# A change to a kernel

A Trainium2 kernel in Tile for eight cores. Each change is traced through the code before it is run; then its result is given, and at the end why.

## The inputs

From the reference program:

~~~python
D_MODEL = 2048
BATCH = 1
SEQ = 256
DEPTH = 1
MEM_LEN = 256
D_FF = 256 * math.ceil(8 * D_MODEL / 3 / 256)
BRANCH_WIDTH = D_MODEL // 2
N_BRANCH = 3
CONV_WIDTH = BRANCH_WIDTH
CONV_K = 3
NSA_HEAD_DIM = 64
NSA_HEADS = BRANCH_WIDTH // NSA_HEAD_DIM
NSA_GROUPS = 4
NSA_HPG = NSA_HEADS // NSA_GROUPS
NSA_KV = NSA_GROUPS * NSA_HEAD_DIM
CMP_LEN = 32
CMP_STRIDE = 16
CMP_HIDDEN = 4 * NSA_HEAD_DIM
SLC_LEN = 64
SLC_TOP = 16
WIN = 512
Q_BLOCK = 128
MEM_HEADS = 4
MEM_HEAD_DIM = BRANCH_WIDTH // MEM_HEADS
EPS = 1e-6
NEG_INF = -1e30
FORCE_SCORE = 1e9
IN_SPLITS = (CONV_WIDTH, CONV_WIDTH, CONV_WIDTH,
             NSA_HEADS * NSA_HEAD_DIM,
             6 * NSA_KV,
             3 * NSA_HEADS,
             MEM_HEADS * MEM_HEAD_DIM,
             N_BRANCH * D_MODEL)
D_IN = sum(IN_SPLITS)
kernel_name = 'hybrid_conv_nsa_mem_macaron'
~~~

The reference program's inputs, by name, type and shape, before any split over the cores:

~~~text
x: bfloat16 [1, 256, 2048]
mem: bfloat16 [1, 256, 2048]
ffn1_norm: bfloat16 [1, 2048]
ffn1_w_gate: bfloat16 [1, 2048, 5632]
ffn1_w_up: bfloat16 [1, 2048, 5632]
ffn1_w_down: bfloat16 [1, 5632, 2048]
mix_norm: bfloat16 [1, 2048]
mem_norm: bfloat16 [1, 2048]
w_in: bfloat16 [1, 2048, 12848]
conv_w: bfloat16 [1, 3, 1024]
nsa_q_norm: bfloat16 [1, 64]
nsa_kc_norm: bfloat16 [1, 64]
nsa_ks_norm: bfloat16 [1, 64]
nsa_kw_norm: bfloat16 [1, 64]
cmp_pe_k: bfloat16 [1, 32, 64]
cmp_w1_k: bfloat16 [1, 2048, 256]
cmp_w2_k: bfloat16 [1, 256, 64]
cmp_pe_v: bfloat16 [1, 32, 64]
cmp_w1_v: bfloat16 [1, 2048, 256]
cmp_w2_v: bfloat16 [1, 256, 64]
w_mem_kv: bfloat16 [1, 2048, 2048]
mem_q_norm: bfloat16 [1, 256]
mem_k_norm: bfloat16 [1, 256]
w_branch: bfloat16 [1, 3, 1024, 2048]
w_o: bfloat16 [1, 2048, 2048]
ffn2_norm: bfloat16 [1, 2048]
ffn2_w_gate: bfloat16 [1, 2048, 5632]
ffn2_w_up: bfloat16 [1, 2048, 5632]
ffn2_w_down: bfloat16 [1, 5632, 2048]
~~~

## The kernel

This version passes the check below. Parts that the changes do not touch are left out, as marked.

~~~python
import concourse.bass as bass
from concourse import mybir
BF = mybir.dt.bfloat16
F16 = mybir.dt.float16
F32 = mybir.dt.float32
A = mybir.AluOpType
AF = mybir.ActivationFunctionType
AX = mybir.AxisListType
GROUPS = [list(range(8))]
ALL = ("core_a", "core_b", "hbm")
EPS = 1e-6
NEG = -1e30
DEPTH = 3
HS = 1.0 / 16.0
KORD = list(range(0, 16, 2)) + list(range(1, 16, 2))
def input_shard_spec():
    c2 = (None, None, ALL)
    return {
        "ffn1_w_gate": c2,
        "ffn1_w_up": c2,
        "ffn1_w_down": (None, ALL, None),
        "ffn2_w_gate": c2,
# ... lines 23 to 33 left out
def kernel(tc, ins, outs):
    nc = tc.nc
    pe, ve, se, gp, sy = nc.tensor, nc.vector, nc.scalar, nc.gpsimd, nc.sync
    out = outs[0]
    from contextlib import ExitStack
    with ExitStack() as st:
# ... lines 40 to 45 left out
        def S(shape, dt, tag, pool=p1):
            return pool.tile(shape, dt, name=tag, tag=tag)
        def ACC(shape, dt=F32):
            return pa.tile(shape, dt, name="acc", tag="acc")
        def TP(shape, dt=F32):
            return pt.tile(shape, dt, name="tp", tag="tp")
        class Carve:
            def __init__(self, t, off=0):
                self.t, self.off = t, off
# ... lines 55 to 70 left out
        def wait_on(i, on):
            tc.add_manual_dep(i.ins, on.ins.name, mybir.DependencyInfo(mybir.DependencyClass.Sync, mybir.DependencyReason.DATA),
                              reason="stream order")
        def issue(dst, src, depth=DEPTH, after=None):
            i = sy.dma_start(out=dst, in_=src)
            if after is not None:
                wait_on(i, after)
            if len(loads) >= depth:
                wait_on(i, loads[-depth])
            loads.append(i)
        pending = []
        def load(dst, src, depth=DEPTH):
            pending.append((dst, src, depth))
        def flow(n, after=None):
            for j in range(min(n, len(pending))):
                dst, src, depth = pending.pop(0)
                issue(dst, src, depth, after if j == 0 else None)
# ... lines 88 to 96 left out
        V_MEM, V_MIX, V_F2, V_CONV, V_Q, V_KC, V_KS, V_KW, V_MQ, V_MK = 16, 32, 34, 36, 39, 40, 41, 42, 43, 45
        pid = nc.partition_id()
        grp = pid // 2
        hf = pid % 2
        def load_gu(tile_, gate, up, n0):
            for parts, n in ((((gate, 0, 352, 0), (up, 0, 352, 768)), n0), (((gate, 352, 704, 352),), 8), (((up, 352, 640, 1120),), 8),
                             (((up, 640, 704, 704),), 16)):
                for k in range(0, 16, n):
                    for w, c0, c1, o in parts:
                        load(tile_[:, k:k + n, o:o + c1 - c0],
                             w[0, k * 128:(k + n) * 128, c0:c1].rearrange("(k p) f -> p k f", p=128), 4 if n < 8 else DEPTH)
# ... lines 108 to 123 left out
        win = ins["w_in"][0, :, :].rearrange("(k p) f -> p k f", p=128)
# ... lines 125 to 138 left out
        def warm(n):
            ps = TP([128, 512])
            for _ in range(n):
                pe.matmul(ps[:], wz[:, 0:128], wz[:], start=True, stop=True)
        warm(11)
        id32 = S([128, 128], F32, "id32")
        gp.memset(id32[:], 0.0)
        gp.affine_select(out=id32[:], in_=id32[:], compare_op=A.not_equal, fill=1.0, base=0,
                         pattern=[[-1, 128]], channel_multiplier=1)
        mhalf = S([128, 8], F32, "mhalf")
        gp.memset(mhalf[:], -0.5)
        phalf = S([128, 8], F32, "phalf")
        gp.memset(phalf[:], 0.5)
        idb = S([128, 128], BF, "idb")
        id16 = S([128, 128], F16, "id16")
        ve.tensor_copy(idb[:], id32[:])
        ve.tensor_copy(id16[:], id32[:])
        id8 = S([128, 128], BF, "id8")
        ve.tensor_scalar_mul(id8[:], id32[:], 2.0 * HS)
# ... lines 158 to 165 left out
        def rpow(dst, src, n, half=mhalf):
            gp.tensor_tensor(dst, src, half[0:src.shape[0], 0:n], op=A.pow)
        def ms_of(ss, n, dim, tag):
            m = S([ss.shape[0], n], F32, tag)
            ve.tensor_scalar(m[:], ss, 1.0 / dim, EPS, op0=A.mult, op1=A.add)
            return m
        def sumsq(src, jk, eng, acc):
            if eng is se:
                se.activation(jk, src, AF.Square, accum_out=acc)
            else:
                ve.scalar_tensor_tensor(jk, src, 1.0, src, op0=A.mult, op1=A.mult, accum_out=acc)
        def prep_a(src, dst, tag):
            ss = S([128, 2, 3], F32, tag + "ss")
            ve.memset(ss[:], 0.0)
            jk = dst[:, :, :].rearrange("p k t -> p (k t)")
            for a, c0, c1, eng, i in ((0, 0, 1024, se, 0), (0, 1024, 2048, ve, 1), (1, 0, 1024, se, 0), (1, 1024, 1536, ve, 1), (1, 1536, 2048, se, 2)):
                sumsq(src[:, a, c0:c1], jk[:, a * 2048 + c0:a * 2048 + c1], eng, ss[:, a, i:i + 1])
            s2 = S([128, 2], F32, tag + "s2")
            ve.tensor_reduce(s2[:], ss[:], axis=AX.X, op=A.add)
            m = ms_of(s2[:], 2, 2048, tag + "ms")
            r = S([128, 2], F32, tag + "r")
            rpow(r[:], m[:], 2)
            return m, r
        def prep_d(r, tag):
            dg = S([128, 2, 128], F16, tag + "dg")
            for a in range(2):
                ve.tensor_scalar_mul(dg[:, a, :], id32[:], r[:, a:a + 1])
            return dg
        def prep_b(src, g, dst, dg, ks):
            for k in ks:
                ps = TP([128, 256])
                for a in range(2):
                    pe.matmul(ps[:, a * 128:(a + 1) * 128], src[:, a, k * 128:(k + 1) * 128], dg[:, a, :], start=True, stop=True)
                if k % 2 == 0:
                    ve.tensor_scalar_mul(dst[:, k, :], ps[:], g[:, k:k + 1])
                else:
                    se.activation(dst[:, k, :], ps[:], AF.Copy, scale=g[:, k:k + 1])
        h1 = S([128, 16, 256], F16, "hT")
# ... lines 204 to 210 left out
        ve.tensor_copy(vt1[:], pv[:])
        gp.memset(wd[64:128, 5, :], 0.0)
        def vrow(r, n, src):
            gp.dma_start(out=vec[r:r + n, :], in_=src)
        vrow(16, 16, ins["mem_norm"][0, :].rearrange("(k p) -> k p", p=128))
        vrow(32, 2, ins["mix_norm"][0, :].rearrange("(k p) -> k p", p=128))
        vrow(34, 2, ins["ffn2_norm"][0, :].rearrange("(k p) -> k p", p=128))
        vrow(36, 3, ins["conv_w"][0, :, :])
        for i, nm in enumerate(("nsa_q_norm", "nsa_kc_norm", "nsa_ks_norm", "nsa_kw_norm")):
            for d in range(2):
                gp.dma_start(out=vec[39 + i:40 + i, d * 64:(d + 1) * 64], in_=ins[nm][0:1, :])
        vrow(43, 2, ins["mem_q_norm"][0, :].rearrange("(k p) -> k p", p=128))
        vrow(45, 2, ins["mem_k_norm"][0, :].rearrange("(k p) -> k p", p=128))
        w2 = S([32, 2, 8, 64], BF, "w2")
        pes = S([32, 2, 64], BF, "pes")
        for i, sfx in enumerate(("k", "v")):
            gp.dma_start(out=pes[:, i, :], in_=ins["cmp_pe_" + sfx][0, :, :])
            gp.dma_start(out=w1[:, i, :, :], in_=ins["cmp_w1_" + sfx][0, :, :].rearrange("(l d) c -> d l c", d=64))
            gp.dma_start(out=w2[:, i, :, :], in_=ins["cmp_w2_" + sfx][0, :, :].rearrange("(r c) d -> c r d", c=32))
        msk = S([128, 128], BF, "msk")
        gp.memset(msk[:], 0.0)
        gp.affine_select(out=msk[:], in_=msk[:], compare_op=A.is_ge, fill=NEG, base=0,
                         pattern=[[-1, 128]], channel_multiplier=1)
        cmk = S([128, 2, 2, 16], BF, "cmk")
        gp.memset(cmk[:], 0.0)
        for a in range(2):
            gp.affine_select(out=cmk[:, a, :, :], in_=cmk[:, a, :, :], compare_op=A.is_ge, fill=NEG,
                             base=a * 128 - 31, pattern=[[0, 2], [-16, 16]], channel_multiplier=1)
        gp.memset(cmk[:, :, :, 15:16], NEG)
        av = S([128, 2], F32, "av")
        gp.memset(av[:], 1.0)
        gp.affine_select(out=av[:], in_=av[:], compare_op=A.is_ge, fill=0.0, base=-31,
                         pattern=[[128, 2]], channel_multiplier=1)
        def bcast_diag(cols):
            ds = []
            for a in range(2):
                d = S([128, 128], F32, "bdg", p2)
                ve.tensor_scalar_mul(d[:], id32[:], cols[:, a:a + 1])
                ds.append(d)
            return ds
        def bcast_row(ds, o):
            ps = TP([128, 256])
            for a in range(2):
                pe.matmul(ps[:, a * 128:(a + 1) * 128], ones32[:], ds[a][:], start=True, stop=True)
            se.copy(o[:], ps[:, 0:256])
        def bcast(cols, o):
            bcast_row(bcast_diag(cols), o)
        def mmk(ps, lf, rf, ks, first, last):
            for k in ks:
                i = pe.matmul(ps, lf(k), rf(k), start=(first and k == ks[0]), stop=(last and k == ks[-1]))
            return i
        allk = list(range(16))
# ... lines 263 to 272 left out
        def token_rstd(stt, tag):
            tot = S([128, 2], F32, tag + "t")
            ve.tensor_reduce(tot[:], stt.rearrange("p r a -> p a r"), axis=AX.X, op=A.add)
            m = ms_of(tot[:], 2, 2048, tag + "m")
            r = S([128, 2], F32, tag)
            rpow(r[:], m[:], 2)
            return r
        with tc.collective(replica_groups=GROUPS, shared_outs=[a2d[0], a2d[1], x1A[:], stA[:], kvmA[:]], sems=6) as cc:
            pg, pu = {}, {}
            def hidden1(f):
                t = S([128, 256], F32, "sg", p2)
                se.activation(t[:], pg[f][:], AF.Tanh, scale=0.5)
                v = S([128, 256], F32, "sv", p2)
                ve.scalar_tensor_tensor(v[:], t[:], 1.0, pg[f][:], op0=A.add, op1=A.mult)
                ve.scalar_tensor_tensor(hid1[:, f, :], pu[f][:], 0.5 * HS, v[:], op0=A.mult, op1=A.mult)
            def gu1(dct, gi, f):
                dct[f] = ACC([128, 256])
                mmk(dct[f][:], lambda k: wgu[:, k, gi * 768 + f * 128:gi * 768 + (f + 1) * 128], lambda k: h1[:, k, :], allk, True, True)
            for f in (0, 1):
                pg[f], pu[f] = ACC([128, 256]), ACC([128, 256])
            def first_tiles(k):
                for gi, dct in ((0, pg), (1, pu)):
                    for f in (0, 1):
                        pe.matmul(dct[f][:], wgu[:, k, gi * 768 + f * 128:gi * 768 + (f + 1) * 128], h1[:, k, :], start=k == 0, stop=k == 15)
# ... lines 297 to 304 left out
            sinv = S([128, 2], F32, "sinv")
            ve.tensor_scalar(sinv[:], rmsx[:], 1.0, None, op0=A.add)
            ve.reciprocal(s32[:], sinv[:])
            ve.tensor_copy(s16[:], s32[:])
# ... lines 309 to 316 left out
            for a in range(2):
                d = S([128, 128], F16, "bdg", p2)
                ve.tensor_scalar_mul(d[:], id16[:], sf[:, a:a + 1])
                pe.matmul(sps[:, a * 128:(a + 1) * 128], ones16[:], d[:], start=True, stop=True)
            se.copy(sb[:], sps[:])
            pvv = TP([128, 48], BF)
            pe.transpose(pvv[:], vec[:], idb[0:48, 0:48])
            vt = S([128, 48], F32, "vt")
            ve.tensor_copy(vt[:], pvv[:])
            gmix = S([128, 2], F32, "gmix")
            ve.tensor_scalar_mul(gmix[:], vt[:, V_MIX:V_MIX + 2], 0.5 / HS)
            gu1(pu, 1, 2)
            hidden1(2)
            gu1(pu, 1, 3)
            hidden1(3)
            ps = ACC([128, 256])
            mmk(ps[:], lambda k: wgu[:, k, 640:768], lambda k: h1[:, k, :], allk, True, True)
            t = S([128, 256], F32, "sg", p2)
            se.activation(t[0:64, :], ps[0:64, :], AF.Tanh, scale=0.5)
            v = S([128, 256], F32, "sv", p2)
            ve.scalar_tensor_tensor(v[0:64, :], t[0:64, :], 1.0, ps[0:64, :], op0=A.add, op1=A.mult)
            ve.scalar_tensor_tensor(hid1[0:64, 5, :], ps[64:128, :], 0.5 * HS, v[0:64, :], op0=A.mult, op1=A.mult)
            gu1(pg, 0, 4)
            gu1(pu, 1, 4)
            hidden1(4)
            bw = S([128, 16 * 1408], BF, "B")
            wmg = bw[:, 0:16 * 768].rearrange("p (k n f) -> p k n f", k=16, n=3)
            wbr = bw[:, 16 * 768:16 * 1152].rearrange("p (n k f) -> p n k f", n=3, k=8)
            wo = bw[:, 16 * 1152:16 * 1408].rearrange("p (k f) -> p k f", k=16)
            for n in (0, 2, 1):
                for k in range(0, 16, 8):
                    load(wmg[:, k:k + 8, n, :], win[:, k:k + 8, bass.ds(6704 + n * 2048 + pid * 256, 256)])
            for n in (0, 2, 1):
                load(wbr[:, n, :, :], ins["w_branch"][0, n, :, :].rearrange("(k p) f -> p k f", p=128))
            wo_src = ins["w_o"][0, :, :].rearrange("(k p) f -> p k f", p=128)
            for k in range(0, 16, 8):
                load(wo[:, k:k + 8, :], wo_src[:, k:k + 8, :])
            sq = S([128, 2, 256], BF, "sq")
            JORD = (0, 1, 2, 3, 5, 4)
            def down1(par, rs_, together=1):
                for r0 in range(rs_[0], rs_[-1] + 1, together):
                    pss = [ACC([128, 256]) for _ in range(together)]
                    for js in (JORD[0:5], JORD[5:6]):
                        for i, ps in enumerate(pss):
                            d = 2 * (r0 + i) + par
                            for j in js:
                                last = pe.matmul(ps[:], wd[:, j, d * 128:(d + 1) * 128], hid1[:, j, :], start=j == 0, stop=j == 4)
                    for i, ps in enumerate(pss):
                        if (r0 + i) % 2 == 0:
                            se.copy(a2s[par][:, r0 + i, :], ps[:])
                        else:
                            ve.tensor_copy(a2s[par][:, r0 + i, :], ps[:])
                return last
            def send1(par):
                inc = cc.remote_dma_broadcast_einops(a2d[par], a2s[par], remote_sem=cc.sems[par], rearrange="R p S f -> S p R f")
                cc.wait_inc(cc.sems[par], inc, acquire=[a2d[par]])
            def sum1(dt):
                xo = S([128, 256], F16, "xo", p2)
                ps = ACC([128, 256])
                for a in range(2):
                    pe.matmul(ps[:, a * 128:(a + 1) * 128], xt[:, a, bass.ds(pid * 256 + dt * 128, 128)], id8[:],
                              start=a == 0, stop=False, skip_group_check=True)
                for r in range(8):
                    last = pe.matmul(ps[:], id16[:], a2d[dt][:, r, :], start=False, stop=r == 7, skip_group_check=True)
                ve.scalar_tensor_tensor(xo[:], ps[:], gmix[:, dt:dt + 1], sb[:], op0=A.mult, op1=A.mult)
                inc = cc.remote_dma_broadcast_einops(x1A[:, :, dt, :], xo[:], remote_sem=cc.sems[2 + dt], repeat="R p f -> S p R f")
# ... lines 383 to 391 left out
            for r in range(8):
                last = down1(1, range(r, r + 1))
                if r == 0:
                    flow(5, last)
                if r == 2:
                    dgm = prep_d(rm, "m")
                if r >= 2:
                    prep_b(mt_, vt[:, V_MEM:V_MEM + 16], memT, dgm, range((r - 2) * 8 // 3, (r - 1) * 8 // 3))
            send1(1)
            km = S([128, 2, 256], F16, "km")
            def kvm(m):
                pk = ACC([128, 256])
                last = mmk(pk[:], lambda k: memT[:, k, m * 128:(m + 1) * 128], lambda k: wkm[:, k, :], allk, True, True)
                se.activation(km[:, m, :], pk[:], AF.Copy)
                return last
            last = sum1(0)
            flow(1, last)
            kvm(0)
            last = sum1(1)
            last = kvm(1)
            flow(1, last)
            pst = TP([128, 2])
            for a in range(2):
# ... lines 415 to 425 left out
            rsh = S([128, 1], F32, "rsh")
            ve.tensor_copy(rsh[:], rs[:, bass.ds(hf, 1)])
        b2 = S([128, 5120], F16, "hidA")
        b2b = S([128, 5120], F16, "hidB")
        kvh = [b2[:, a * 2560:(a + 1) * 2560] for a in range(2)]
        ycA = b2b[:, 0:2048].bitcast(BF).rearrange("p (r t) -> p r t", r=8)
        ymA = b2b[:, 2048:4096].rearrange("p (r d t) -> p r d t", r=8, d=2)
        ynA = S([128, 8, 256], F16, "ynA")[:]
# ... lines 434 to 437 left out
        x2T, x2b, xo2 = cl([128, 2, 2, 128], F32), cl([128, 2, 2, 128], BF), cl([128, 2, 2, 128], BF)
        c_xt = Carve(S([128, 4096], F16, "xt"))
        c_b2 = Carve(b2b, 4096)
        with tc.collective(replica_groups=GROUPS, shared_outs=[kvh[0], kvh[1], ycA, ymA, hcA[:]], sems=6) as cc:
            hk = lambda k: x1A[:, k // 2, k % 2, :]
            pq = [ACC([128, 326]) for _ in range(2)]
            def qkv(ks, first):
                for a in range(2):
                    last = mmk(pq[a][:], lambda k: hk(k)[:, a * 128:(a + 1) * 128], lambda k: wqkv[:, k, :], ks, first, not first)
                return last
            pc = [None] * 3
            def bcu(i):
                pc[i] = ACC([128, 256])
                mmk(pc[i][:], lambda k: wbcu[:, k, i * 128:(i + 1) * 128], hk, KORD, True, True)
            def send(dst, src, i, pat):
                inc = cc.remote_dma_broadcast_einops(dst, src, remote_sem=cc.sems[i], repeat=pat)
                cc.wait_inc(cc.sems[i], inc, acquire=[dst])
# ... lines 455 to 461 left out
            ve.memset(qT[:], 0.0)
            cu = c_xt([128, 258], F32)
            ve.memset(cu[:, 0:2], 0.0)
            vc = S([128, 64], F16, "vc")
            ve.memset(vc[:], 0.0)
            kcn = S([16, 2, 64], F16, "kcn")
            ve.memset(kcn[:], 0.0)
            Pc = c_me([128, 2, 2, 128], F16)
            ve.memset(Pc[:], 0.0)
            gq = S([128, 1], F32, "gq")
            ve.tensor_scalar_mul(gq[:], vt[:, V_Q:V_Q + 1], 0.125)
            gmm = S([128, 2], F32, "gmm")
            ve.scalar_tensor_tensor(gmm[:], vt[:, V_MQ:V_MQ + 2], 1.0 / 16.0, vt[:, V_MK:V_MK + 2], op0=A.mult, op1=A.mult)
            qkv(KORD[0:8], True)
            rbd = bcast_diag(rs)
            qkv(KORD[8:16], False)
            kvs = cs([128, 2, 320], F16)
            glg = S([128, 2, 6], F32, "glg")
            for a in range(2):
                ve.tensor_scalar_mul(kvs[:, a, :], pq[a][:, 0:320], rs[:, a:a + 1])
                send(kvh[a].rearrange("p (r f) -> p r f", r=8), kvs[:, a, :], a, "R p f -> S p R f")
            for a in range(2):
                ve.tensor_scalar_mul(glg[:, a, :], pq[a][:, 320:326], rs[:, a:a + 1])
            pm = ACC([128, 256])
            last = mmk(pm[:], lambda k: x1A[:, k // 2, k % 2, bass.ds(hf * 128, 128)], lambda k: wqm[:, k, :], allk, True, True)
            flow(5, last)
            kmr = S([128, 2], F32, "kmr")
            kmo = c_b2([128, 2, 256], F16)
            vmo = c_b2([128, 2, 256], F16)
            ve.tensor_copy(kmo[:].unsqueeze(1), kvmA[:, bass.ds(grp, 1), :, :])
            for m in range(2):
                jk = S([128, 256], F32, "sg", p2)
                se.activation(jk[:], kmo[:, m, :], AF.Square, accum_out=kmr[:, m:m + 1])
            kmm = ms_of(kmr[:], 2, 256, "kmm")
            kmp = S([128, 2], F32, "kmp")
            rpow(kmp[:], kmm[:], 2)
            qmf = cs([128, 256], F32)
            se.activation(qmf[:], pm[:], AF.Copy, scale=rsh[:, 0:1])
            qmss = S([128, 1], F32, "qmss")
            jk = S([128, 256], F32, "sg", p2)
            se.activation(jk[:], qmf[:], AF.Square, accum_out=qmss[:])
            qmm = ms_of(qmss[:], 1, 256, "qmm")
            qmr = S([128, 1], F32, "qmr")
            rpow(qmr[:], qmm[:], 1)
            bcu(1)
            bcu(2)
            ve.tensor_copy(vmo[:].unsqueeze(1), kvmA[:, bass.ds(grp + 4, 1), :, :])
            for m in range(2):
                ve.tensor_scalar_mul(kmo[:, m, :], kmo[:, m, :], kmp[:, m:m + 1])
            qmn = cs([128, 256], F16)
# ... lines 512 to 520 left out
            for a in range(2):
                ve.tensor_copy(kk[:, a, :, :].unsqueeze(2), kv4[a][:, 2:6:2, bass.ds(grp, 1), :])
            ks_ = c_xt([128, 4, 64], F32)
            kkf = kk[:].rearrange("p a t d -> p (a t) d")
            ve.tensor_tensor(ks_[:], kkf, kkf, op=A.mult)
            kss = S([128, 4], F32, "kss")
            ve.tensor_reduce(kss[:], ks_[:], axis=AX.X, op=A.add)
            km_ = ms_of(kss[:], 4, 64, "kms")
            kr = S([128, 4], F32, "kr")
            rpow(kr[:], km_[:], 4)
            qf = cs([128, 2, 128], F16)
            for a in range(2):
                ve.tensor_copy(qf[:, a, :], kvh[a][:, bass.ds(pid * 128, 128)])
            ve.tensor_tensor(ks_[:], qf[:].rearrange("p a (h d) -> p (a h) d", d=64), qf[:].rearrange("p a (h d) -> p (a h) d", d=64), op=A.mult)
            qss = S([128, 4], F32, "qss")
            ve.tensor_reduce(qss[:], ks_[:], axis=AX.X, op=A.add)
            qm_ = ms_of(qss[:], 4, 64, "qms")
            qr = S([128, 4], F32, "qr")
            rpow(qr[:], qm_[:], 4)
            for i in range(2):
                pct = TP([64, 4, 256], F16)
                for g in range(4):
                    for a in range(2):
                        pe.transpose(pct[:, g, a * 128:(a + 1) * 128], kvh[a][:, 1024 + i * 256 + g * 64:1024 + i * 256 + (g + 1) * 64], id16[:])
                se.copy(ct[:, i, 0:3, :], pct[:, 0:3, :])
                ve.tensor_copy(ct[:, i, 3:4, :], pct[:, 3:4, :])
# ... lines 547 to 549 left out
            for d in range(2):
                for m in range(2):
                    pe.transpose(pkm[:, d, m, :], kmo[:, m, d * 128:(d + 1) * 128], id16[:])
            for d in range(2):
                ve.tensor_scalar_mul(kmT[:, d, :], pkm[:, d, :, :].rearrange("p m t -> p (m t)"), gmm[:, d:d + 1])
            bcu(0)
            pqm = TP([128, 2, 128], F16)
            for d in range(2):
                pe.transpose(pqm[:, d, :], qmn[:, d * 128:(d + 1) * 128], id16[:])
            se.copy(qmT[:], pqm[:])
            qn = cs([128, 2, 2, 64], F16)
            ve.tensor_tensor(qn[:].rearrange("p a h d -> p (a h) d"), qf[:].rearrange("p a (h d) -> p (a h) d", d=64),
                             qr[:].unsqueeze(2).to_broadcast([128, 4, 64]), op=A.mult)
            kn = cs([128, 4, 2, 64], F16)
            for d in range(2):
                ve.tensor_tensor(kn[:, :, d, :], kkf, kr[:].unsqueeze(2).to_broadcast([128, 4, 64]), op=A.mult)
            hcs = S([32, 2, 60], F16, "hcs")
            for i in range(2):
                ph = TP([32, 5, 15])
                for l in range(32):
                    pe.matmul(ph[:], w1[:, i, l, :], ct[:, i, :, l:l + 225:16], start=l == 0, stop=l == 31)
                phf = ph[:, 0:4, :].rearrange("p g n -> p (g n)")
                cbh = S([32, 1], F32, "cbh", p2)
                ve.tensor_scalar_mul(cbh[:], ph[:, 4, 0:1], 0.5)
                th = S([32, 60], F32, "th", p2)
                se.activation(th[:], phf, AF.Tanh, scale=0.5, bias=cbh[:, 0:1])
                ah = S([32, 60], F32, "ah", p2)
                ve.tensor_scalar(ah[:], phf, 0.5, cbh[:, 0:1], op0=A.mult, op1=A.add)
                ve.scalar_tensor_tensor(hcs[:, i, :], th[:], 1.0, ah[:], op0=A.add, op1=A.mult)
            send(hcA[:], hcs[:], 3, "R p a f -> S p R a f")
            psm = TP([128, 256])
            for d in range(2):
                pe.matmul(psm[:], qmT[:, d, :], kmT[:, d, :], start=d == 0, stop=d == 1)
            mmx = S([128, 1], F32, "mmx")
            ve.tensor_reduce(mmx[:], psm[:], axis=AX.X, op=A.max, negate=True)
            pmx = cs([128, 256], F16)
            msum = S([128, 1], F32, "msum")
            se.activation(pmx[:], psm[:], AF.Exp, bias=mmx[:, 0:1], accum_out=msum[:])
            pqt = TP([128, 2, 128], F16)
            for a in range(2):
                pe.transpose(pqt[:, a, :], qn[:, a, :, :], id16[:])
            for h in range(2):
                hp = slice(64 * h, 64 * h + 64)
                ve.tensor_scalar_mul(qT[hp, h, :], pqt[hp, :, :].rearrange("p a t -> p (a t)"), gq[hp, :])
            kT = c_xt([128, 2, 256], F16)
            pkt = TP([128, 2, 2, 128], F16)
            for ty in range(2):
                for a in range(2):
                    last = pe.transpose(pkt[:, ty, a, :], kn[:, a * 2 + ty, :, :], id16[:])
            for ty in range(2):
                ve.tensor_scalar_mul(kT[:, ty, :], pkt[:, ty, :, :].rearrange("p a t -> p (a t)"), vt[:, V_KS + ty:V_KS + ty + 1])
            flow(99, last)
            mrc = S([128, 1], F32, "mrc")
            ve.reciprocal(mrc[:], msum[:])
            ve.tensor_scalar_mul(pmx[:], pmx[:], mrc[:, 0:1])
            rb2 = c_xt([128, 256], F32)
            ve.tensor_tensor(rb2[:], rb[:], rb[:], op=A.mult)
            c1 = rb2
            ve.tensor_tensor(c1[:], pc[1][:], rb2[:], op=A.mult)
            ve.tensor_tensor(cu[:, 2:258], pc[2][:], c1[:], op=A.mult)
            b1 = c_xt([128, 256], F32)
            ve.tensor_tensor(b1[:], pc[0][:], rb[:], op=A.mult)
            pT = [c_me([128, 4, 128], F16), c_me([128, 8, 128], F16)]
            rsum = S([128, 2, 2, 3], F32, "rsum")
            P = {}
            def scores(a):
                n = 128 * (a + 1)
                for h in range(2):
                    ps = ACC([128, 2, 256])
                    for ty in range(2):
                        pe.matmul(ps[:, ty, 0:n], qT[:, h, a * 128:(a + 1) * 128], kT[:, ty, 0:n], start=True, stop=False, skip_group_check=True)
                        pe.matmul(ps[:, ty, a * 128:n], idb[:], msk[:], start=False, stop=True, skip_group_check=True)
                    mx = S([128, 2], F32, "mx", p2)
                    ve.tensor_reduce(mx[:], ps[:, :, 0:n], axis=AX.X, op=A.max, negate=True)
                    P[a, h] = c_me([128, 2, n], F16)
                    for ty in range(2):
                        se.activation(P[a, h][:, ty, :], ps[:, ty, 0:n], AF.Exp, bias=mx[:, ty:ty + 1], accum_out=rsum[:, a, h, ty + 1:ty + 2])
            tg = cs([128, 3, 2, 256], F16)
            mgz = {}
            def merge_gate(n, c):
                ps = ACC([128, 256])
                last = mmk(ps[:], lambda k: wmg[:, k, n, c * 128:(c + 1) * 128], hk, allk, True, True)
                mgz[n, c] = ps
                return last
            def merge_act(n, c):
                zg = S([128, 256], F32, "sa", p2)
                ve.tensor_tensor(zg[:], mgz[n, c][:], rb[:], op=A.mult)
                se.activation(tg[:, n, c, :], zg[:], AF.Tanh, scale=0.5)
            def probs(a):
                fac = S([128, 2, 2], F32, "fac", p2)
                ve.reciprocal(fac[:], rsum[:, a, :, 1:3])
                ve.tensor_tensor(fac[:], fac[:], gt[:, a, :, 1:3], op=A.mult)
                for h in range(2):
                    for ty in range(2):
                        ve.tensor_scalar_mul(P[a, h][:, ty, :], P[a, h][:, ty, :], fac[:, h, ty:ty + 1])
            def probs_t(a):
                nk = a + 1
                pp = TP([128, 4 * nk, 128], F16)
                for h in range(2):
                    for ty in range(2):
                        for b in range(nk):
                            pe.transpose(pp[:, (h * 2 + ty) * nk + b, :], P[a, h][:, ty, b * 128:(b + 1) * 128], id16[:])
                if a == 0:
                    se.copy(pT[a][:], pp[:])
                else:
                    se.copy(pT[a][:, 0:4, :], pp[:, 0:4, :])
                    ve.tensor_copy(pT[a][:, 4:8, :], pp[:, 4:8, :])
            mac = cs([128, 2, 2, 128], F32)
            mg = cs([128, 2, 2, 128], BF)
            ymv = ymA.rearrange("p (h f) d t -> p h f d t", f=2)
            br_rhs = {0: lambda k, a: ycA[:, k, a * 128:(a + 1) * 128], 1: lambda k, a: ynA[:, k, a * 128:(a + 1) * 128],
                      2: lambda k, a: ymv[:, k // 2, a, k % 2, :]}
            def branch(n, a):
                ps = ACC([128, 2, 128])
                for c in range(2):
                    for k in range(8):
                        last = pe.matmul(ps[:, c, :], wbr[:, n, k, c * 128:(c + 1) * 128], br_rhs[n](k, a),
                                         start=k == 0, stop=k == 7, skip_group_check=True)
                t = mac[:, a, :, :] if n == 0 else S([128, 2, 128], F32, "sv", p2)[:]
                ve.scalar_tensor_tensor(t, tg[:, n, :, a * 128:(a + 1) * 128], 1.0, ps[:], op0=A.add, op1=A.mult)
                if n == 2:
                    ve.tensor_tensor(mac[:, a, :, :], mac[:, a, :, :], t, op=A.add)
                elif n == 1:
                    ve.tensor_tensor(mg[:, a, :, :], mac[:, a, :, :], t, op=A.add)
                return last
            merge_gate(0, 0)
            PcT = c_me([128, 4, 128], F16)
            pk2 = TP([15, 2, 64])
            for i in range(2):
                for r in range(8):
                    pe.matmul(pk2[:, i, :], hcA[:, r, i, bass.ds(grp * 15, 15)], w2[:, i, r, :], start=r == 0, stop=r == 7)
            kcs = S([15, 64], F32, "kcs")
            kcss = S([15, 1], F32, "kcss")
            se.activation(kcs[:], pk2[:, 0, :], AF.Square, accum_out=kcss[:])
            kcm = ms_of(kcss[:], 1, 64, "kcm")
            kcr = S([15, 1], F32, "kcr")
            rpow(kcr[:], kcm[:], 1)
            ve.tensor_copy(vc[0:15, :], pk2[:, 1, :])
            scores(0)
            ppm = TP([128, 2, 128], F16)
            for m in range(2):
                pe.transpose(ppm[:, m, :], pmx[:, m * 128:(m + 1) * 128], id16[:])
            pmT = c_xt([128, 2, 128], F16)
            ve.tensor_copy(pmT[:], ppm[:])
            merge_gate(0, 1)
            ve.tensor_scalar(gtf, gtf, 1.0, 0.5, op0=A.add, op1=A.mult)
            ve.tensor_tensor(gt[:, :, :, 0], gt[:, :, :, 0], av[:].unsqueeze(2).to_broadcast([128, 2, 2]), op=A.mult)
            for d in range(2):
                ve.tensor_scalar_mul(kcn[0:15, d, :], pk2[:, 0, :], kcr[:, 0:1])
            merge_act(0, 0)
            pkc = TP([128, 16], F16)
            pe.transpose(pkc[:], kcn[:], id16[0:16, 0:16])
            pym = TP([128, 2, 128])
            for d in range(2):
                for m in range(2):
                    pe.matmul(pym[:, d, :], vmo[:, m, d * 128:(d + 1) * 128], pmT[:, m, :], start=m == 0, stop=m == 1)
            ym = S([128, 2, 128], F16, "ym")
            se.copy(ym[:], pym[:])
            send(ymA, ym[:], 4, "R p d t -> S p R d t")
            kcT = S([128, 16], F16, "kcT")
            ve.tensor_scalar_mul(kcT[:], pkc[:], vt[:, V_KC:V_KC + 1])
            scores(1)
            for a in range(2):
                ve.tensor_copy(vv[:, a, :, :].unsqueeze(2), kv4[a][:, 3:6:2, bass.ds(grp, 1), :])
            y0 = c_xt([128, 256], F32)
            ve.tensor_scalar_mul(y0[:], cu[:, 0:256], vt[:, V_CONV:V_CONV + 1])
            ve.scalar_tensor_tensor(y0[:], cu[:, 1:257], vt[:, V_CONV + 1:V_CONV + 2], y0[:], op0=A.mult, op1=A.add)
            ve.scalar_tensor_tensor(y0[:], cu[:, 2:258], vt[:, V_CONV + 2:V_CONV + 3], y0[:], op0=A.mult, op1=A.add)
            yc = S([128, 256], BF, "yc")
            ve.tensor_tensor(yc[:], y0[:], b1[:], op=A.mult)
            send(ycA, yc[:], 2, "R p f -> S p R f")
            merge_act(0, 1)
            merge_gate(2, 0)
            psc = TP([128, 2, 2, 16])
            for a in range(2):
                for h in range(2):
                    pe.matmul(psc[:, a, h, :], qT[:, h, a * 128:(a + 1) * 128], kcT[:], start=True, stop=False, skip_group_check=True)
                    pe.matmul(psc[:, a, h, :], idb[:], cmk[:, a, h, :], start=False, stop=True, skip_group_check=True)
            probs(0)
            mxc = S([128, 4], F32, "mxc")
            psc4 = psc[:].rearrange("p a h n -> p (a h) n")
            ve.tensor_reduce(mxc[:], psc4, axis=AX.X, op=A.max)
            scs = S([128, 4, 16], F32, "scs")
            ve.tensor_tensor(scs[:], psc4, mxc[:].unsqueeze(2).to_broadcast([128, 4, 16]), op=A.subtract)
            ec = S([128, 4, 16], F32, "ec")
            se.activation(ec[:], scs[:], AF.Exp)
            sc_ = S([128, 4], F32, "sc_")
            ve.tensor_reduce(sc_[:], ec[:], axis=AX.X, op=A.add)
            ve.reciprocal(sc_[:], sc_[:])
            ve.tensor_tensor(sc_[:].rearrange("p (a h) -> p a h", a=2), sc_[:].rearrange("p (a h) -> p a h", a=2), gt[:, :, :, 0], op=A.mult)
            ve.tensor_tensor(Pc[:, :, :, 0:16].rearrange("p a h n -> p (a h) n"), ec[:], sc_[:].unsqueeze(2).to_broadcast([128, 4, 16]), op=A.mult)
            merge_gate(2, 1)
            probs_t(0)
            probs(1)
            merge_act(2, 0)
            branch(0, 0)
            probs_t(1)
            merge_act(2, 1)
            wgu2 = S([128, 16, 1408], BF, "E")
            load_gu(wgu2, ins["ffn2_w_gate"], ins["ffn2_w_up"], 8)
            flow(1)
            ppc = TP([128, 4, 128], F16)
            for a in range(2):
                for h in range(2):
                    pe.transpose(ppc[:, a * 2 + h, :], Pc[:, a, h, :], id16[:])
            se.copy(PcT[:], ppc[:])
            branch(2, 0)
        mgA = S([128, 2, 8, 2, 128], BF, "mt")
        x2A = S([128, 2, 8, 2, 128], BF, "hidA")
        st2A = S([128, 8, 2], F32, "st2A")
        with tc.collective(replica_groups=GROUPS, shared_outs=[ynA, mgA[:], x2A[:], st2A[:]], sems=6) as cc:
            py = TP([128, 256])
            for a in range(2):
                nk = a + 1
                for h in range(2):
                    o = py[64 * h:64 * h + 64, a * 128:(a + 1) * 128]
                    first = True
                    for ty in range(2):
                        for b in range(nk):
                            pe.matmul(o, vv[:, b, ty, :], pT[a][:, (h * 2 + ty) * nk + b, :], start=first, stop=False, skip_group_check=True)
                            first = False
                    last = pe.matmul(o, vc[:], PcT[:, a * 2 + h, :], start=False, stop=True, skip_group_check=True)
            yn = c_xt([128, 256], F16)
            ve.tensor_copy(yn[:], py[:])
            send(ynA, yn[:], 0, "R p f -> S p R f")
            last = merge_gate(1, 0)
            merge_act(1, 0)
            flow(1, last)
            merge_gate(1, 1)
            merge_act(1, 1)
            branch(1, 0)
            send(mgA[:, 0, :, :, :], mg[:, 0, :, :], 1, "R p c t -> S p R c t")
            last = branch(0, 1)
            flow(1, last)
            branch(2, 1)
            branch(1, 1)
            send(mgA[:, 1, :, :, :], mg[:, 1, :, :], 2, "R p c t -> S p R c t")
            sq2 = S([128, 2, 2, 128], BF, "sq")
            gf2 = vt[:, V_F2:V_F2 + 2].unsqueeze(2).to_broadcast([128, 2, 128])
            for a in range(2):
                po = ACC([128, 2, 128])
                for dt in range(2):
                    for k in range(16):
                        last = pe.matmul(po[:, dt, :], wo[:, k, dt * 128:(dt + 1) * 128], mgA[:, a, k // 2, k % 2, :],
                                  start=k == 0, stop=k == 15, skip_group_check=True)
                    if a == 0 and dt == 0:
                        flow(1, last)
                ve.scalar_tensor_tensor(x2T[:, a, :, :], po[:], 0.5, x1T[:, :, a * 128:(a + 1) * 128], op0=A.mult, op1=A.add)
                ve.tensor_tensor(xo2[:, a, :, :], x2T[:, a, :, :], gf2, op=A.mult)
                send(x2A[:, a, :, :, :], xo2[:, a, :, :], 3 + a, "R p c t -> S p R c t")
                se.activation(sq2[:, a, :, :], x2T[:, a, :, :], AF.Square)
                se.copy(x2b[:, a, :, :], x2T[:, a, :, :])
            wd2 = S([128, 6, 8, 256], BF, "B")
            wdv = ins["ffn2_w_down"][0, :, :].rearrange("(r f) c -> f r c", f=704)
            for j in range(5):
                load(wd2[:, j, :, :], wdv[j * 128:(j + 1) * 128, :, :])
            for i in range(2):
                load(wd2[64 * i:64 * i + 64, 5, 0:4, :], wdv[640:704, i:8:2, :])
            h2 = lambda k: x2A[:, :, k // 2, k % 2, :]
            pg, pu = {}, {}
            for f in (0, 1):
                pg[f], pu[f] = ACC([128, 256]), ACC([128, 256])
            rf = cs([128, 256], F32)
            rfh = cs([128, 256], F32)
            for a in range(2):
                for ks in (allk[0:8], allk[8:16]):
                    for gi, dct in ((0, pg), (1, pu)):
                        for f in (0, 1):
                            for k in ks:
                                last = pe.matmul(dct[f][:, a * 128:(a + 1) * 128], wgu2[:, k, gi * 768 + f * 128:gi * 768 + (f + 1) * 128],
                                                 x2A[:, a, k // 2, k % 2, :], start=k == 0, stop=k == 15, skip_group_check=True)
                    if a == 0 and ks[0] == 0:
                        flow(99, last)
                        pst = TP([128, 2])
                        for b in range(2):
# ... lines 825 to 827 left out
                        ve.tensor_copy(sts2[:], pst[:])
                        send(st2A[:], sts2[:], 5, "R p f -> S p R f")
            r2 = token_rstd(st2A[:], "r2")
            r2d = bcast_diag(r2)
        hid2 = [S([128, 2, 8, 256], BF, t) for t in ("kvmA", "hT", "xt")]
        outA = S([128, 2, 8, 256], BF, "mt")
        with tc.collective(replica_groups=GROUPS, shared_outs=[h[:] for h in hid2] + [outA[:]], sems=9) as cc:
            bcast_row(r2d, rf)
            ve.tensor_scalar_mul(rfh[:], rf[:], 0.5)
            def hidden2(f, g_ap, u_ap, n):
# ... lines 838 to 842 left out
                ve.tensor_tensor(a_[0:n, :], a_[0:n, :], rfh[0:n, :], op=A.mult)
                ve.scalar_tensor_tensor(v[0:n, :], t[0:n, :], 1.0, a_[0:n, :], op0=A.add, op1=A.mult)
                hs = S([128, 256], BF, "hs", p3)
                ve.tensor_tensor(hs[0:n, :], u_ap, v[0:n, :], op=A.mult)
                if n < 128:
                    ve.tensor_tensor(hs[n:2 * n, :], u_ap, v[0:n, :], op=A.mult)
                send(hid2[f // 2][:, f % 2, :, :], hs[:], f, "R p f -> S p R f")
            def gu2(f):
                pg[f], pu[f] = ACC([128, 256]), ACC([128, 256])
                for gi, dct in ((0, pg), (1, pu)):
                    mmk(dct[f][:], lambda k: wgu2[:, k, gi * 768 + f * 128:gi * 768 + (f + 1) * 128], h2, allk, True, True)
# ... lines 854 to 867 left out
            for a, c0, n in ((0, 0, 256), (1, 0, 128), (1, 128, 128)):
# ... lines 869 to 872 left out
                for j, r in downs:
                    w = wd2[:, 5, r // 2, c0:c0 + n] if j == 5 else wd2[:, j, r, c0:c0 + n]
                    pe.matmul(ps[:, 0:n], hid2[j // 2][:, j % 2, r, a * 128:(a + 1) * 128], w,
                              start=False, stop=(j, r) == downs[-1], skip_group_check=True)
                ve.tensor_scalar_mul(oo[:, a, c0:c0 + n], ps[:, 0:n], 0.5)
                send(outA[:, a, :, c0:c0 + n], oo[:, a, c0:c0 + n], 6 + a + c0 // 128, "R p f -> S p R f")
                sy.dma_start(out=out[0, a * 128:(a + 1) * 128, :].rearrange("p (r f) -> p r f", r=8)[:, :, c0:c0 + n],
                             in_=outA[:, a, :, c0:c0 + n])
~~~

## The check

Each version is built for the chip and then run in the instruction-level simulator with its race detector on. The run must end, and the outputs must be finite and agree with the reference within bounds. A version can fail by a data race, a semaphore race, a deadlock, NaN or inf, wrong values, a read of memory that it has not written, or a refusal by the build. The simulator fills memory that was never written with NaN and refuses most reads of bytes that still belong to an earlier tile. Tile gives a tile its slot at its first write; tiles of one tag take their slots in the order in which the code first writes them, while other ready work may be reordered; a deadlock over slots is found when the kernel is built.

## Change 1, to the kernel above

~~~diff
--- before.py
+++ after.py
@@ -345,12 +345,12 @@
             wo = bw[:, 16 * 1152:16 * 1408].rearrange("p (k f) -> p k f", k=16)
             for n in (0, 2, 1):
                 for k in range(0, 16, 8):
-                    load(wmg[:, k:k + 8, n, :], win[:, k:k + 8, bass.ds(6704 + n * 2048 + pid * 256, 256)])
+                    load(wmg[:, k:k + 8, n, :], win[:, k:k + 8, bass.ds(6704 + n * 2048 + pid * 256, 256)], 2 if n == 1 else DEPTH)
             for n in (0, 2, 1):
-                load(wbr[:, n, :, :], ins["w_branch"][0, n, :, :].rearrange("(k p) f -> p k f", p=128))
+                load(wbr[:, n, :, :], ins["w_branch"][0, n, :, :].rearrange("(k p) f -> p k f", p=128), 2)
             wo_src = ins["w_o"][0, :, :].rearrange("(k p) f -> p k f", p=128)
             for k in range(0, 16, 8):
-                load(wo[:, k:k + 8, :], wo_src[:, k:k + 8, :])
+                load(wo[:, k:k + 8, :], wo_src[:, k:k + 8, :], 2)
             sq = S([128, 2, 256], BF, "sq")
             JORD = (0, 1, 2, 3, 5, 4)
             def down1(par, rs_, together=1):
@@ -484,7 +484,7 @@
                 ve.tensor_scalar_mul(glg[:, a, :], pq[a][:, 320:326], rs[:, a:a + 1])
             pm = ACC([128, 256])
             last = mmk(pm[:], lambda k: x1A[:, k // 2, k % 2, bass.ds(hf * 128, 128)], lambda k: wqm[:, k, :], allk, True, True)
-            flow(5, last)
+            flow(6, last)
             kmr = S([128, 2], F32, "kmr")
             kmo = c_b2([128, 2, 256], F16)
             vmo = c_b2([128, 2, 256], F16)
@@ -587,7 +587,8 @@
             se.activation(pmx[:], psm[:], AF.Exp, bias=mmx[:, 0:1], accum_out=msum[:])
             pqt = TP([128, 2, 128], F16)
             for a in range(2):
-                pe.transpose(pqt[:, a, :], qn[:, a, :, :], id16[:])
+                last = pe.transpose(pqt[:, a, :], qn[:, a, :, :], id16[:])
+            flow(99, last)
             for h in range(2):
                 hp = slice(64 * h, 64 * h + 64)
                 ve.tensor_scalar_mul(qT[hp, h, :], pqt[hp, :, :].rearrange("p a t -> p (a t)"), gq[hp, :])
@@ -595,10 +596,9 @@
             pkt = TP([128, 2, 2, 128], F16)
             for ty in range(2):
                 for a in range(2):
-                    last = pe.transpose(pkt[:, ty, a, :], kn[:, a * 2 + ty, :, :], id16[:])
+                    pe.transpose(pkt[:, ty, a, :], kn[:, a * 2 + ty, :, :], id16[:])
             for ty in range(2):
                 ve.tensor_scalar_mul(kT[:, ty, :], pkt[:, ty, :, :].rearrange("p a t -> p (a t)"), vt[:, V_KS + ty:V_KS + ty + 1])
-            flow(99, last)
             mrc = S([128, 1], F32, "mrc")
             ve.reciprocal(mrc[:], msum[:])
             ve.tensor_scalar_mul(pmx[:], pmx[:], mrc[:, 0:1])
@@ -685,6 +685,13 @@
             kcr = S([15, 1], F32, "kcr")
             rpow(kcr[:], kcm[:], 1)
             ve.tensor_copy(vc[0:15, :], pk2[:, 1, :])
+            y0 = c_xt([128, 256], F32)
+            gp.tensor_scalar_mul(y0[:], cu[:, 0:256], vt[:, V_CONV:V_CONV + 1])
+            gp.scalar_tensor_tensor(y0[:], cu[:, 1:257], vt[:, V_CONV + 1:V_CONV + 2], y0[:], op0=A.mult, op1=A.add)
+            gp.scalar_tensor_tensor(y0[:], cu[:, 2:258], vt[:, V_CONV + 2:V_CONV + 3], y0[:], op0=A.mult, op1=A.add)
+            yc = S([128, 256], BF, "yc")
+            gp.tensor_tensor(yc[:], y0[:], b1[:], op=A.mult)
+            send(ycA, yc[:], 2, "R p f -> S p R f")
             scores(0)
             ppm = TP([128, 2, 128], F16)
             for m in range(2):
@@ -711,13 +718,6 @@
             scores(1)
             for a in range(2):
                 ve.tensor_copy(vv[:, a, :, :].unsqueeze(2), kv4[a][:, 3:6:2, bass.ds(grp, 1), :])
-            y0 = c_xt([128, 256], F32)
-            ve.tensor_scalar_mul(y0[:], cu[:, 0:256], vt[:, V_CONV:V_CONV + 1])
-            ve.scalar_tensor_tensor(y0[:], cu[:, 1:257], vt[:, V_CONV + 1:V_CONV + 2], y0[:], op0=A.mult, op1=A.add)
-            ve.scalar_tensor_tensor(y0[:], cu[:, 2:258], vt[:, V_CONV + 2:V_CONV + 3], y0[:], op0=A.mult, op1=A.add)
-            yc = S([128, 256], BF, "yc")
-            ve.tensor_tensor(yc[:], y0[:], b1[:], op=A.mult)
-            send(ycA, yc[:], 2, "R p f -> S p R f")
             merge_act(0, 1)
             merge_gate(2, 0)
             psc = TP([128, 2, 2, 16])
@@ -747,7 +747,7 @@
             merge_act(2, 1)
             wgu2 = S([128, 16, 1408], BF, "E")
             load_gu(wgu2, ins["ffn2_w_gate"], ins["ffn2_w_up"], 8)
-            flow(1)
+            flow(2)
             ppc = TP([128, 4, 128], F16)
             for a in range(2):
                 for h in range(2):
@@ -769,12 +769,12 @@
                             pe.matmul(o, vv[:, b, ty, :], pT[a][:, (h * 2 + ty) * nk + b, :], start=first, stop=False, skip_group_check=True)
                             first = False
                     last = pe.matmul(o, vc[:], PcT[:, a * 2 + h, :], start=False, stop=True, skip_group_check=True)
+            flow(1, last)
             yn = c_xt([128, 256], F16)
             ve.tensor_copy(yn[:], py[:])
             send(ynA, yn[:], 0, "R p f -> S p R f")
-            last = merge_gate(1, 0)
+            merge_gate(1, 0)
             merge_act(1, 0)
-            flow(1, last)
             merge_gate(1, 1)
             merge_act(1, 1)
             branch(1, 0)
@@ -792,7 +792,7 @@
                     for k in range(16):
                         last = pe.matmul(po[:, dt, :], wo[:, k, dt * 128:(dt + 1) * 128], mgA[:, a, k // 2, k % 2, :],
                                   start=k == 0, stop=k == 15, skip_group_check=True)
-                    if a == 0 and dt == 0:
+                    if a == 1 and dt == 0:
                         flow(1, last)
                 ve.scalar_tensor_tensor(x2T[:, a, :, :], po[:], 0.5, x1T[:, :, a * 128:(a + 1) * 128], op0=A.mult, op1=A.add)
                 ve.tensor_tensor(xo2[:, a, :, :], x2T[:, a, :, :], gf2, op=A.mult)
~~~

### Trace

1. The diff in order.
 - `load(wmg...)` takes depth 2 for n == 1, and `load(wbr...)` and `load(wo...)` take depth 2. This touches `bw` (tag "B") and the sync-queue waits made in `issue`.
 - After `pm`, `flow(5, last)` becomes `flow(6, last)`.
 - `flow(99, last)` moves from after the `pkt` transposes to after the `pqt` transposes, and `last` is assigned there.
 - The convolution block (`y0`, `yc`, send of `ycA` on semaphore 2) moves from after `scores(1)` to before `scores(0)`, and from `ve` to `gp`.
 - `flow(1)` after `load_gu` becomes `flow(2)` (`wgu2`, tag "E").
 - The `flow(1, last)` that followed `merge_gate(1, 0)` moves to after the `py` matmuls.
 - The flow in the output projection fires at a == 1, dt == 0 instead of a == 0, dt == 0.

2. Depth. `if len(loads) >= depth: wait_on(i, loads[-depth])` runs before `loads.append(i)`. With depth 3 a load waits for the third previous one; with depth 2, for the second previous one. Could a load wait for something issued after it? `loads` holds only loads already issued, so every such edge points backwards in sync order. An example: loads L0, L1, L2 exist, and L3 with depth 2 waits for L1. Could a weaker chain release bytes too early? Depth orders the stream only; the data dependencies on `bw` come from Tile's tracking of the accesses. The edges stay acyclic.

3. `flow(6, last)`. One more pending item is issued after `pm`. Some of the queue's earlier content is left out, so which slice is sixth cannot be settled here. `pending.pop(0)` keeps the order whatever the counts are, so no slice is skipped or duplicated. Only the first item gets `after`. Could the extra load block something needed by the code between this point and the later flow? The sync queue would have to wait on a tile whose release needs a later sync load. The readers that follow, `bcu(1)`, `bcu(2)`, `bcu(0)` and the `w1` matmuls, use earlier loads or `gp` DMAs (`w1` is loaded by `gp.dma_start`). The flows before them are partly left out, but a larger count only brings items forward, so nothing a reader needs is issued later than before.

4. `flow(99, last)` after `pqt`. Does `last` have a value of the right kind? `last = pe.transpose(pqt[:, a, :], qn[:, a, :, :], id16[:])` gives an instruction, as the old line did. What does the transpose wait on? On `qn`, built from `qf` and `qr`, and so on `kvh`, received by remote DMA; no pending load is in that chain on the printed lines. Is a later user of `last` damaged by the removed assignment at `pkt`? Later uses each assign again before they read: the `py` loop and `branch` do. The flow empties the queue, so `wmg`, `wbr` and `wo` are all issued before `merge_gate(0, 0)`, as they were. That closes it.

5. Operands of the moved convolution.
 - `cu[:, 0:2]` is zeroed by `ve.memset(cu[:, 0:2], 0.0)`.
 - `cu[:, 2:258]` is written by `ve.tensor_tensor(cu[:, 2:258], pc[2][:], c1[:], op=A.mult)`.
 - `b1` is written by `ve.tensor_tensor(b1[:], pc[0][:], rb[:], op=A.mult)`.
 - `vt` is written in the first collective.
 
 All of these stand before the new position. The slices are 0:256, 1:257 and 2:258 of 258 columns, so they are in bounds.

6. Legality on GpSimd. The Trainium skill's PSUM page says GpSimd cannot touch PSUM. Is any operand there? `cu` and `b1` are carved from `c_xt`, that is `S([128, 4096], F16, "xt")`, an SBUF tile; `vt` comes from `S`, as does `yc`, and `y0` from `c_xt`. The PSUM inputs `pc[...]` are consumed by `ve`. All operands are [128, 256] and the scalars are [128, 1] fp32. `tensor_scalar_mul` and `tensor_tensor` are ordinary elementwise forms. For `scalar_tensor_tensor` on GpSimd the Trainium skill does not say whether it is supported. This stays as a residual risk of refusal; no printed line forbids it.

7. Ordering on GpSimd. `y0` is written by one `gp` instruction and read and rewritten by the next. The skill's GPSIMD page warns that consecutive Pool instructions are not a barrier between cores. Is a different core's share read? Each instruction covers partitions 0 to 127 with the same start, so core k reads only what core k wrote (16k to 16k+15). Tile also tracks the dependencies, and no critical section is open. The crossing from `ve` writes of `cu` and `b1` to `gp` is a tracked dependency. The neighbours on `gp`, `rpow(kcr[:], ...)` before and the next `gp` work after, touch other bytes.

8. Carved space. `y0` now takes its piece before `pmT`. The same pieces are taken in total: y0 1024 bytes, pmT 512, yn 512. Does a piece land on live bytes? `Carve` is partly left out, but it keeps a running `off`; swapping two pieces leaves the end unchanged, and pieces are disjoint. Both sizes are multiples of 4, so `y0` stays aligned for fp32. `yc` has its own tag and one tile.

9. The send. `send(ycA, yc[:], 2, ...)` uses semaphore 2 once. The other sends of this collective use 0, 1, 3 and 4, each once. The issue order was 0, 1, 3, 4, 2 and is now 0, 1, 3, 2, 4. Can increments mix? Each wait is on its own semaphore with `inc` from its own broadcast. Can the order cross between cores? All eight run the same program, so the order is the same everywhere. Could `ycA` arrive on bytes still in use? `ycA` is `b2b[:, 0:2048]`, while `c_b2` starts at 4096 and `ymA` covers 2048 to 4096; `ycA` is in `shared_outs`, opened at the collective's start. Does the send need something that waits for it? `yc` needs `pc`, `rb`, `cu`; the earlier `kcr` on `gp` needs `hcA`, sent before by every core. No cycle appears. Reader `branch(0, 0)` comes later, after the acquire.

10. `wgu2`. `load_gu(..., 8)` makes gate and up for k 0:8, gate and up for k 8:16, two gate pieces, two up pieces and one last up piece: 9 loads. Old flows: 1+1+1+1, then 99. New: 2+1+1+1, so five are issued before `flow(99, last)`, then four more and the seven of `wd2`. That last flow waits on the matmuls with a == 0 and k 0:8, f 0 and 1: columns 0:256 and 768:1024. They lie in loads 1 and 2, issued by `flow(2)`. Does the fifth load's new wait, on a `po` matmul with a == 1, sit ahead of a needed load? That matmul needs `mgA[:, 1]` and `wo`; neither needs `wgu2`. Loads 3 and 4 are issued earlier, at `py` and `branch(0, 1)`. The `flow(1, last)` after `py` waits on `py` matmuls that read `vv`, `pT`, `vc` and `PcT`, none of them from the pending stream.

11. Slots. `wd2` (tag "B") is still written first at `flow(99)`, after the last `wo` reader in code. `wgu2` is first written at the same place as before. The order of first writes in tags is unchanged.

12. Weighing. No printed line yields a race, a cycle or an unwritten read. The riskiest new access is the `gp` read of `cu` and `b1`, closed by the `ve` writes that precede it and Tile's dependency tracking. The remaining doubt is a refusal of `gp.scalar_tensor_tensor`, and beneath it a hang through left-out flow lines. The forecast is a pass.

Verdict before the run: it passes the check (chance of passing: 77 in 100).

### Result

The version was refused by the build.

~~~text
ValueError: I-1277: Engine Pool is invalid for TensorScalarPtr instruction. Must be DVE. A scalar_tensor_tensor runs only on the Vector engine (DVE), and the compiler refuses the program. Use nc.vector.scalar_tensor_tensor
~~~

## Trying a fix

Steps 6 and 12 left this refusal as a doubt. The message's `TensorScalarPtr` on Pool is `gp.scalar_tensor_tensor`, called twice on `y0`, for taps `V_CONV + 1` and `V_CONV + 2`; both must run on `ve`. No other printed `gp` line uses it, so the first product and `yc` stay there.

~~~diff
--- before.py
+++ after.py
@@ -688,6 +688,6 @@
             y0 = c_xt([128, 256], F32)
             gp.tensor_scalar_mul(y0[:], cu[:, 0:256], vt[:, V_CONV:V_CONV + 1])
-            gp.scalar_tensor_tensor(y0[:], cu[:, 1:257], vt[:, V_CONV + 1:V_CONV + 2], y0[:], op0=A.mult, op1=A.add)
-            gp.scalar_tensor_tensor(y0[:], cu[:, 2:258], vt[:, V_CONV + 2:V_CONV + 3], y0[:], op0=A.mult, op1=A.add)
+            ve.scalar_tensor_tensor(y0[:], cu[:, 1:257], vt[:, V_CONV + 1:V_CONV + 2], y0[:], op0=A.mult, op1=A.add)
+            ve.scalar_tensor_tensor(y0[:], cu[:, 2:258], vt[:, V_CONV + 2:V_CONV + 3], y0[:], op0=A.mult, op1=A.add)
             yc = S([128, 256], BF, "yc")
             gp.tensor_tensor(yc[:], y0[:], b1[:], op=A.mult)
~~~

Both refused instructions now run on the Vector engine with the operands they had before the change. `y0` passes from `gp` to `ve` and back to `gp`, which Tile orders by its tracked accesses, and no space or count changes. What remains is a refusal of `gp.tensor_scalar_mul` with its [128, 1] scalar, or a fault in the moved flows that the build error hid. Both look less likely than a pass. Chance of passing: 84 in 100.

The patched version passed the check.

The run confirms that moving the two calls to `ve` removes the refusal, and that the build takes `gp.tensor_scalar_mul` with its [128, 1] scalar and the final `gp.tensor_tensor`; the patched version was not run on a chip. The patch cures the fault for the check. It gives up Pool for two of the four convolution instructions and adds two engine crossings on `y0`. The moved flows passed only together with the rest.

## Why change 1 failed

The deciding rule comes from the message: a `scalar_tensor_tensor` runs only on the Vector engine. It is a rule about operation and engine, so SBUF operands and legal shapes do not help. Before the change the whole convolution block ran on `ve`, as does every other printed call of this instruction, so no printed line broke the rule.

On a chip. The build refuses this version, so no program exists and nothing reaches a chip.

The trace in hindsight. Step 6 reached the right place and left it open as a "residual risk of refusal". It was right that the operands lie in SBUF, and its view that `tensor_scalar_mul` and `tensor_tensor` are acceptable on GpSimd is borne out by the patched version. The error was to let "no printed line forbids it" weigh toward acceptance. The printed code gave a hint, not a proof: every printed `scalar_tensor_tensor` in the passing kernel is on `ve`, while printed `gp` compute there is `memset`, `affine_select` and `tensor_tensor`.

Step 9 holds: the old sends on the printed lines of that collective ran 0, 1, 3, 4, 2 and the new ones 0, 1, 3, 2, 4, each has its own semaphore, and `branch(0, 0)` reads after the acquire.

Step 12 named this refusal first among its remaining doubts; its false step was to forecast a pass, at 77 in 100, with that doubt unresolved. Its other doubt, a hang through the flow lines, did not show in the patched version, which keeps the changed flows.

To carry over. When a change puts a `scalar_tensor_tensor` on an engine other than `nc.vector`, check the instruction against the engine before its operands: this build accepts it only on the Vector engine.
